# Hybrid transformer block: gated linear attention, convolution, pooling and MLP

A Trainium2 kernel in raw Bass, and a series of changes to it. Each change is traced through the code, then its result is given.

The kernel keeps its activations in SBUF and forms each large product on TensorE from high and low parts, adding high-by-high, high-by-low and low-by-high terms in PSUM. At the start, ScalarE squares the input blocks and VectorE sums the first seven squares. TensorE computes four pairs of modulation jobs, `modulation_rows` and `modulation_turned`, which alternate between the two banks of `sm`. ScalarE's `copy_rows` and VectorE's `modulation` empty those banks and produce `ab1`; ScalarE then applies `ab1` to the normalized blocks and writes `a_hi` and `c_hi`, and VectorE's `low1` writes the remainders that `first_products` consumes. Pool scales some blocks and splits the streamed weights. All ordering between engines comes from explicit semaphores such as `small_done`, `small_free`, `ab_made`, `h1_hi` and `h1_lo`.

## The inputs

The reference program's inputs, by name, type and shape:

~~~text
x: float32 [1, 1024, 1024]
c: float32 [1, 1024]
ctx: float32 [1, 256, 1024]
c_ctx: float32 [1024]
w_mod: float32 [1, 1024, 6144]
b_mod: float32 [1, 6144]
norm1_w: float32 [1, 1024]
norm2_w: float32 [1, 1024]
w_in: float32 [1, 1024, 2592]
gla_gate_w: float32 [1, 2, 16, 256]
gla_gate_b: float32 [1, 2, 256]
gla_norm_w: float32 [1, 128]
conv_w: float32 [1, 3, 256]
pool_w: float32 [1, 4, 64, 64]
pool_scale: float32 [1, 256]
w_out: float32 [1, 1024, 1024]
w_mlp1: float32 [1, 1024, 4096]
w_mlp2: float32 [1, 4096, 1024]
final_norm_w: float32 [1024]
~~~

## The kernel

This version passes the check below. Parts that the changes do not touch are left out, as marked.

~~~python
from contextlib import ExitStack
import concourse.bass as bass
from concourse import mybir
F32 = mybir.dt.float32
F32R = mybir.dt.float32r
U8 = mybir.dt.uint8
U32 = mybir.dt.uint32
ALU = mybir.AluOpType
ACT = mybir.ActivationFunctionType
P = 128
D = 1024
KT = D // P
N = 1024
NC = 256
NA = N + NC
HALF = 512
HEADS, DK, DV = 4, 64, 128
CH = 64
NCH = N // CH
TT = N // P
SEG = 64
NSEG = N // SEG
PADW = SEG + 16
WINDOWS = (2, 4, 8, 16)
RANK = 16
TAU = 16.0
EPS = 1e-6
NFC = 4
CK = D
KIB = 1024
PROJ = ["V0", "V1", "V2", "V3", "K0", "K1", "Q0", "Q1", "P0", "P1", "CC0", "CH0", "CB0",
        "R0", "R1", "CC1", "CH1", "R2", "R3", "CB1"]
NPROJ = len(PROJ)
MAIN = ["G", "V0", "g0", "V1", "g1", "V2", "g2", "V3", "g3"] + PROJ[4:]
M_OF = {name: m for m, name in enumerate(MAIN)}
M_OUT = len(MAIN)
M_MLP = M_OUT + KT
T_OUT = NPROJ
T_MLP = T_OUT + KT
NSTREAM = T_MLP + 2 * NFC * KT
LO_H2 = KT
LO_HID = LO_H2 + 2 * KT
PLAN = {}
def put(tile, slot, *job):
    PLAN.setdefault((tile, slot), []).append(job)
def put_all(first, step, *jobs):
    for n, job in enumerate(jobs):
        put((first + step * n) // KT, (first + step * n) % KT, *job)
# ... lines 49 to 55 left out
HEAD_AT = (9 * 8 + 5, 11 * 8, 13 * 8 + 1, 14 * 8 + 6)
UPD_AT = (0, 0, 11 * 8 + 2, 12 * 8)
CHAIN_AT = (7 * 8 + 1, 9 * 8 - 2, 11 * 8 + 7, 12 * 8 + 7)
# ... lines 59 to 73 left out
IN_GATES = ((0, 1), (2, 3, 4), (5, 6, 7), (8, 9, 10))
MOD_SLOT = {41 + 5 * _i // 2: 11 + _i for _i in range(21)}
# ... lines 76 to 79 left out
MIX_ORDER = [0, 1, 6, 7, 4, 2, 3, 5]
NORM1_DVE = 5
GROUPS = 3
ROWS = 32 * GROUPS
H_ORDER = (4, 5, 6, 7, 0, 1, 2, 3)
H2_POOL = ((6,), (6, 0, 3))
H2_DVE = tuple(tuple(k for k in H_ORDER if k not in H2_POOL[half]) for half in range(2))
OUT_DVE = 5
OUT_ORDER = (0, 1, 5, 2, 3, 6, 4, 7)
BANKED = ("vt", "kt", "kc", "cs", "u", "A", "ns", "pl", "md")
SMALL = [(_name, _j) for _j in range(KT // 2) for _name in ("rows", "turn")]
# ... lines 91 to 93 left out
S_OF = {job: s for s, job in enumerate(SMALL)}
COLS = {}
# ... lines 96 to 101 left out
NSMALL = _at
NFIRST = COLS["inv"][0]
def hybrid_trunk(nc, wstream, wg_in, wm1, wm2, xt, ct, small_in, gw_in, out):
    ctx = ExitStack()
    with ctx:
        cursor = [(nc.sbuf_base + 63) // 64 * 64]
        def at(name, shape, dt, offset):
            return nc.alloc_sbuf_tensor_at(name, shape, dt, offset=offset)
        def area(nbytes):
            start = cursor[0]
            cursor[0] += (nbytes + 31) // 32 * 32
            assert cursor[0] <= nc.sbuf_usable_end, cursor
            return start
# ... lines 115 to 117 left out
        HA = area(64 * KIB)
# ... lines 119 to 122 left out
        def col(name, rows=P):
            a, b = COLS[name]
            return small[0:rows, a:b]
        def one_col(name, i, rows=slice(0, P)):
            return small[rows, COLS[name][0] + i:COLS[name][0] + i + 1]
# ... lines 128 to 134 left out
        STATE = area(4 * P * 4)
        state = at("state", [P, HEADS, DV], F32, STATE)
        wg_parts = at("wg_parts", [P, KT, 4 * RANK], F32R, STATE)
        PM = area(NSEG * PADW)
        pmask = at("pmask", [P, NSEG, PADW], U8, PM)
        wg = at("wg", [P, KT, 32], F32, PM)
        EARLY = area(4 * KIB)
# ... lines 142 to 149 left out
        ZB = area(16 * KIB)
        ZC = area(16 * KIB)
        ZA = area(16 * KIB)
        ZD = area(8 * KIB)
        ZE = area(16 * KIB)
        ZT = area(16 * KIB)
        ZF = cursor[0]
# ... lines 157 to 191 left out
        X = at("X", [P, KT, N], F32, ZB)
        h_hi = at("h_hi", [P, KT, N], F32R, ZA)
        h_lo = at("h_lo", [P, KT, N], F32R, ZA + 32 * KIB)
        ZG = ZA + 64 * KIB
# ... lines 196 to 201 left out
        main = ctx.enter_context(nc.psum_tensor("main", [P, 2, N], F32))
        ob = ctx.enter_context(nc.psum_tensor("ob", [P, N], F32))
        sm = ctx.enter_context(nc.psum_tensor("sm", [P, 2, HALF], F32))
        def sem(name):
            return ctx.enter_context(nc.semaphore(name))
# ... lines 207 to 285 left out
        def chain(eng, s):
            count = [0]
            def link(ins):
                count[0] += 1
                ins.then_inc(s, 1)
                eng.wait_ge(s, count[0])
            return link
        def main_freed(m):
            return main_free[m % 2], m // 2 + 1
        def ctx_freed(m):
            return ctx_free[m % 2], m // 2 + 1
        def small_freed(s):
            return small_free[s % 2], s // 2 + 1
        def stream_free(t):
            return M_OF[PROJ[t]] + 1 if t < NPROJ else M_OUT + t - NPROJ + 1
        def chunks_of(n):
            return range(8 * (n // 2) + n % 2, 8 * (n // 2) + 8, 2)
        def xg_count(k, half):
            return k + 1 if k < KT - 2 else KT - 1 + 2 * half + k - (KT - 2)
        def by_tile(ap):
            return ap.rearrange("p (t e) -> p t e", e=DV)
        def y_gla(h):
            return vtok[:, :, h * DV:(h + 1) * DV]
        def mix_block(k):
            if k < 4:
                return y_gla(k), by_tile
            return (yconv[:, k - 4, :] if k < 6 else ypool[:, k - 6, :]), (lambda ap: ap)
        def mix_parts(k):
            n = MIX_ORDER.index(k)
            return (early_hi[:, n, :], early_lo[:, n, :]) if n < 2 else (a_hi[:, k, :], a_lo[:, k, :])
# ... lines 316 to 319 left out
            def load_wmod(j):
                sp.dma_start(wmod[j][:, :, :].rearrange("p k c -> p (k c)"), wm1[j]).then_inc(wmod_loaded[j], 16)
            def load_tile(t):
                if t >= 2:
                    sp.wait_ge(split_done, t - 1)
                sp.dma_start(raw[:, t % 2, :, :].rearrange("p k c -> p (k c)"), wstream[t]).then_inc(raw_loaded[t % 2], 16)
            def load_mod(n):
                if n >= 2:
                    sp.wait_ge(mod_taken, n - 1)
                sp.dma_start(mbuf[:, n % 2, :], wm2[n // KT, n % KT]).then_inc(mbuf_loaded[n % 2], 16)
# ... lines 330 to 370 left out
        def _(pool):
# ... lines 372 to 380 left out
            def split(b, n, linked):
                pool.tensor_tensor(w_hi[:, b, :, :], raw[:, b, :, :], ones.unsqueeze(1).broadcast_to([P, KT, P]),
                                   ALU.mult).then_inc(linked, 1)
                pool.wait_ge(linked, n)
                pool.tensor_tensor(w_lo[:, b, :, :], raw[:, b, :, :], w_hi[:, b, :, :].bitcast(F32),
                                   ALU.subtract).then_inc(split_done, 1)
            for t in range(NPROJ):
# ... lines 388 to 391 left out
                if PROJ[t] == "P0":
                    pool.wait_ge(small_done, S_OF[("cs", 1)] + 1)
                    pool.wait_ge(gate_exp, HEADS)
                    pool.memset(a_f[:, :, :], 0.0)
# ... lines 396 to 408 left out
                if t == 0:
                    pool.wait_ge(rs1_made, 1)
                    for k in range(NORM1_DVE, KT):
                        pool.tensor_tensor(xs[:, k, :], xs[:, k, :], rs1[:, :], ALU.mult).then_inc(x_scaled_pool, 1)
                    pool.wait_ge(wg_split, 1)
                    link(pool.memset(pmask[:, :, :], 1))
                    pool.memset(pmask[:, :, 0], 0).then_inc(masks_made, 1)
            for t in (T_OUT, T_OUT + 1):
                pool.wait_ge(raw_loaded[t % 2], 16 * (t // 2 + 1))
                pool.wait_ge(tile_done, stream_free(t - 2))
                split(t % 2, t + 1, hi_made)
            def split_pairs(first, last):
                with pool.Fori(first, last) as i:
                    for b in range(2):
                        pool.wait_ge(raw_loaded[b], i * 16 + 16)
                        pool.wait_ge(tile_done, i * 2 + (b - 2 + M_OUT - T_OUT + 1))
                        split(b, i * 2 + (b + 1), hi_made)
            split_pairs(T_OUT // 2 + 1, T_MLP // 2)
            def scale_blocks(half):
                cols = slice(half * HALF, (half + 1) * HALF)
                pool.wait_ge(rs2_made, half + 1)
                for k in H2_POOL[half]:
                    pool.wait_ge(xg_made, xg_count(k, half))
                    pool.tensor_tensor(xg[:, k, cols], xg[:, k, cols], rs2[:, cols], ALU.mult).then_inc(h2_scaled_pool, 1)
# ... lines 433 to 445 left out
        def _(pe):
            def of_a(k):
                return a_hi[:, k, :], a_lo[:, k, :]
            def of_h(k):
                return h_hi[:, k, :], h_lo[:, k, :]
            def product(bank, slot, parts, order=range(KT), ready=None, after=None):
                for n, k in enumerate(order):
                    if ready is not None:
# ... lines 454 to 462 left out
                ins.then_inc(tile_done, 1)
            def half_product(bank, slot, parts, half, order=range(KT), ready=None, within=None):
                for n, k in enumerate(order):
                    if ready is not None:
# ... lines 467 to 475 left out
            def squares_summed(acc_made, nth, s_out, half):
                pe.wait_ge(acc_made, KT + half)
                cols = slice(half * HALF, (half + 1) * HALF)
                pe.matmul(sm[:, half, :], ones, acc2[:, cols], start=True, stop=False)
                pe.wait_ge(sq_last, 2 * nth + half + 1)
                pe.matmul(sm[:, half, :], ones, sq2[:, cols], start=False, stop=True).then_inc(s_out, 1)
            def context_product(m, w_h, w_l, rows):
                for k in range(KT):
                    for w, x, begin, end in ((w_h, c_hi, k == 0, False), (w_h, c_lo, False, False),
# ... lines 485 to 487 left out
                return ins
            def modulation_rows(j):
                s = S_OF[("rows", j)]
                if s >= 2:
                    pe.wait_ge(*small_freed(s - 2))
                pe.wait_ge(wmod_loaded[j], 16)
                for k in range(KT):
                    g = k % GROUPS
                    ins = pe.matmul(sm[32 * g:32 * g + 32, s % 2, :], silu_wide[:, k, :], wmod[j][:, k, :],
                                    start=(k < GROUPS), stop=(k >= KT - GROUPS))
                ins.then_inc(small_done, 1)
            def modulation_turned(j):
                s = S_OF[("turn", j)]
                if s >= 2:
                    pe.wait_ge(*small_freed(s - 2))
                pe.wait_ge(*small_freed(S_OF[("rows", j)]))
                for q in range(4):
                    ins = pe.matmul(sm[:, s % 2, 2 * q:2 * q + 2], mrow[:, j % 2, q * P:(q + 1) * P], fold[0:ROWS, :],
                                    start=True, stop=True)
                ins.then_inc(small_done, 1)
            pe.wait_ge(c_ready, 1)
            pe.wait_ge(small_in_done, 16)
            for squares, ready, n in ((acc1, acc1_made, KT - 1), (sq1[:, (KT - 1) % 2, :], sq1_made, KT)):
# ... lines 511 to 520 left out
            def begin_small(job):
                s = S_OF[job]
                pe.wait_ge(*small_freed(s - 2))
                return s % 2
            def v_to_tokens(h, i):
# ... lines 526 to 529 left out
                for q in range(4 if i < 2 else 2):
                    ins = pe.transpose(sm[:, b, q * P:(q + 1) * P], vtmp[:, (4 * i + q) * P:(4 * i + q + 1) * P], ident)
                ins.then_inc(small_done, 1)
            def k_to_tokens(h, i):
                b = begin_small(("kt", h, i))
                pe.wait_ge(*main_freed(M_OF[f"K{h // 2}"]))
                for q in range(4):
                    ins = pe.transpose(sm[:, b, q * P:(q + 1) * P], ku[:, h, (4 * i + q) * P:(4 * i + q + 1) * P], ident)
                ins.then_inc(small_done, 1)
            def kc_to_tokens(p):
                b = begin_small(("kc", p))
                pe.wait_ge(*ctx_freed(M_OF[f"K{p}"]))
                for hh in range(2):
                    for q in range(2):
                        ins = pe.transpose(sm[:, b, (2 * hh + q) * P:(2 * hh + q + 1) * P],
                                           kuc[:, 2 * p + hh, q * P:(q + 1) * P], ident)
                ins.then_inc(small_done, 1)
            def context_state(p):
                b = begin_small(("cs", p))
                pe.wait_ge(*small_freed(S_OF[("kc", p)]))
                pe.wait_ge(*small_freed(S_OF[("vt", 3, 2)]))
                for hh in range(2):
                    h = 2 * p + hh
                    for q, v in enumerate((vct0, vct1)):
                        ins = pe.matmul(sm[:, b, hh * DV:(hh + 1) * DV], kctok[:, h, q, :], v[:, h * DV:(h + 1) * DV],
                                        start=(q == 0), stop=(q == 1))
                ins.then_inc(small_done, 1)
            def updates(h, n):
                b = begin_small(("u", h, n))
                for i in range(2):
                    pe.wait_ge(*small_freed(S_OF[("kt", h, i)]))
                    pe.wait_ge(*small_freed(S_OF[("vt", 3, i)]))
                rows = slice((n % 2) * CH, (n % 2 + 1) * CH)
                for q, c in enumerate(chunks_of(n)):
                    ins = pe.matmul(sm[:, b, q * DV:(q + 1) * DV], ktok[rows, h % 2, c // 2, :],
                                    vtok[rows, c // 2, h * DV:(h + 1) * DV], start=True, stop=True)
                ins.then_inc(small_done, 1)
            def scores(h, i, d):
                b = begin_small(("A", h, i, d))
                rows = slice(d * DK, (d + 1) * DK)
                pe.wait_ge(*main_freed(M_OF[f"Q{h // 2}"]))
                for q in range(4):
                    t = slice((4 * i + q) * P, (4 * i + q + 1) * P)
                    ins = pe.matmul(sm[:, b, q * P:(q + 1) * P], ku[rows, h, t], qe[rows, h, t], start=True, stop=True)
                ins.then_inc(small_done, 1)
            def outputs(h, i):
                pe.wait_ge(states_decayed, 2 * h + i + 1)
# ... lines 577 to 591 left out
            def head_sums(h, i):
                b = begin_small(("ns", h, i))
                pe.wait_ge(sqo_made, h + 1)
                pe.matmul(sm[:, b, :], ones, sqo[:, i * HALF:(i + 1) * HALF], start=True, stop=True).then_inc(small_done, 1)
            def pool_product(i, half):
                b = begin_small(("pl", i, half))
# ... lines 598 to 600 left out
                pe.matmul(sm[:, b, :], small[:, a:a + P], ypool[:, i, half * HALF:(half + 1) * HALF],
                          start=True, stop=True).then_inc(small_done, 1)
            def mod_product(g):
                b = begin_small(("md", g))
                pe.wait_ge(mod_taken, KT * (g + 1))
                for j in range(KT):
                    ins = pe.matmul(sm[:, b, j:j + 1], macc[:, j * P:(j + 1) * P], ones[:, 0:1], start=True, stop=True)
                ins.then_inc(small_done, 1)
            jobs = {"vt": v_to_tokens, "kt": k_to_tokens, "kc": kc_to_tokens, "cs": context_state, "u": updates,
                    "A": scores, "O": outputs, "ns": head_sums, "pl": pool_product, "md": mod_product}
            def gate_products(j):
                m = M_OF[f"g{j}"]
                pe.wait_ge(*main_freed(m - 2))
                pe.wait_ge(*ctx_freed(m - 2))
                if j == 0:
                    pe.wait_ge(*main_freed(M_OF["G"]))
                    pe.wait_ge(*ctx_freed(M_OF["G"]))
                    pe.wait_ge(z_copied, 2)
                    pe.wait_ge(gw_split, 1)
                pe.matmul(ob[:, (m % 2) * HALF:(m % 2) * HALF + NC], gw_parts[:, j, :], zsb[:, N:NA], start=True, stop=True)
                for half in range(2):
                    ins = pe.matmul(main[:, m % 2, half * HALF:(half + 1) * HALF], gw_parts[:, j, :],
                                    zsb[:, half * HALF:(half + 1) * HALF], start=True, stop=True)
                ins.then_inc(tile_done, 1)
            def first_products(k):
                pe.wait_ge(h1_lo, k + 1)
                begin, end = k == 0, k == KT - 1
                def both(m, rows, w, x, c, b, e):
                    for half in range(2):
                        pe.matmul(main[rows, m, half * HALF:(half + 1) * HALF], w,
                                  x[:, k, half * HALF:(half + 1) * HALF], start=b, stop=e)
                    return pe.matmul(ob[rows, m * HALF:m * HALF + NC], w, c[:, k, :], start=b, stop=e)
                steps = [lambda: both(0, slice(0, 4 * RANK), wg_parts[:, k, :], a_hi, c_hi, begin, end),
                         lambda: both(0, slice(0, 2 * RANK), wg_parts[:, k, 0:2 * RANK], a_lo, c_lo, False, False)]
                for step in reversed(steps) if end else steps:
                    ins = step()
                if end:
                    ins.then_inc(tile_done, 1)
                for w, x, c, b, e in ((w_hi, a_hi, c_hi, begin, False), (w_hi, a_lo, c_lo, False, False),
                                      (w_lo, a_hi, c_hi, False, end)):
                    ins = both(1, slice(0, P), w[:, 0, k, :], x, c, b, e)
                if end:
                    ins.then_inc(tile_done, 1)
            pe.wait_ge(wg_split, 1)
            pe.wait_ge(split_done, 1)
            first_products(0)
            modulation_rows(2)
            modulation_turned(2)
            first_products(1)
            modulation_rows(3)
            modulation_turned(3)
            for k in range(2, KT):
                first_products(k)
            gate_products(0)
            for t, name in enumerate(PROJ[1:], 1):
                m = M_OF[name]
                pe.wait_ge(split_done, t + 1)
                if m <= M_OF["K1"]:
                    pe.wait_ge(*ctx_freed(m - 2))
                    context_product(m, lambda k: w_hi[:, t % 2, k, :], lambda k: w_lo[:, t % 2, k, :], P)
                pe.wait_ge(*main_freed(m - 2))
                def small_jobs(k, t=t):
                    for job in PLAN.get((t, k), ()):
                        if job[0] in jobs:
                            jobs[job[0]](*job[1:])
                product(m % 2, t % 2, of_a, after=small_jobs)
                small_jobs(KT - 1)
                if name in ("V1", "V2", "V3"):
                    gate_products(int(name[1]))
            def out_pair(m_free, t_ready, first):
# ... lines 671 to 673 left out
                    def mixed(n, k):
                        pe.wait_ge(lo_made, n + 1)
# ... lines 676 to 687 left out
            last_pair(KT // 2 - 1 + (M_OUT - 2) // 2 + 1, T_OUT + KT - 1, acc2_made, 0, sums2_done, mix_parts, MIX_ORDER)
            def mlp_pair(parts, m_free, t_ready, ready=None):
                for b in range(2):
                    pe.wait_ge(split_done, t_ready + b)
                    pe.wait_ge(main_free[1 - b], m_free + b)
                    product(1 - b, b, parts, ready=ready if b == 0 else None)
            free0, ready0 = (M_MLP - 2) // 2 + 1, T_MLP + 1
            def normed(half, n):
                pe.wait_ge(lo_made, LO_H2 + half * KT + n + 1)
# ... lines 697 to 705 left out
            def second(base, pairs=KT // 2):
                def squared(n, k):
                    pe.wait_ge(lo_made, base + (LO_HID + n + 1 - KT // 2))
                mlp_pair(of_a, base + free0, base * 2 + ready0, squared)
                with pe.Fori(1, pairs) as i:
                    mlp_pair(of_a, i + base + free0, i * 2 + (base * 2 + ready0))
# ... lines 712 to 723 left out
        def _(act):
            act.preload_act_table_set("natural_log_exp_and_others")
            link = chain(act, act_chain)
            def rsqrt(dst, src, width, s_out, free=None):
                ins = act.activation(dst, src, ACT.Ln, bias=col("eps"), scale=1.0 / width)
                if free is None:
                    link(ins)
                else:
                    ins.then_inc(free[0], 1)
                    act.wait_ge(*free)
                ins = act.activation(dst, dst, ACT.Exp, scale=-0.5)
                return ins if s_out is None else ins.then_inc(s_out, 1)
            act.wait_ge(small_in_done, 16)
            act.activation(csig[:, :], col("cc"), ACT.Exp, scale=-1.0).then_inc(c_exp, 1)
            act.wait_ge(ctx_loaded, 16)
            def copy_rows(j):
                s = S_OF[("rows", j)]
                act.wait_ge(small_done, s + 1)
                if j >= 2:
                    act.wait_ge(small_done, S_OF[("turn", j - 2)] + 1)
                act.activation(mrow[:, j % 2, :], sm[0:ROWS, s % 2, :], ACT.Copy).then_inc(small_free[s % 2], 1)
            for k in range(KT):
                act.wait_ge(x_loaded[k], 16)
                if k >= 2:
                    act.wait_ge(acc1_made, k - 1)
                act.activation(sq1[:, k % 2, :], xs[:, k, :], ACT.Square).then_inc(sq1_made, 1)
            act.wait_ge(sums1_done, 1)
            rsqrt(rs1[:, 0:N], main[:, 1, :], D, None)
            rsqrt(rs1[:, N:NA], ob[:, HALF:HALF + NC], D, rs1_made)
            copy_rows(0)
            copy_rows(1)
            for k in range(KT):
                if k < NORM1_DVE:
                    act.wait_ge(x_scaled, k + 1)
                else:
                    act.wait_ge(x_scaled_pool, k - NORM1_DVE + 1)
                act.wait_ge(ab_made, k // 2 + 1)
                act.activation(xs[:, k, 0:N], xs[:, k, 0:N], ACT.Identity, bias=ab1[:, k, 0:1], scale=ab1[:, k, 2:3])
                act.activation(xs[:, k, N:NA], xs[:, k, N:NA], ACT.Identity, bias=ab1[:, k, 1:2],
                               scale=ab1[:, k, 3:4]).then_inc(h1_made, 1)
                act.wait_ge(h1_made, k + 1)
                act.activation(a_hi[:, k, :], xs[:, k, 0:N], ACT.Copy)
                act.activation(c_hi[:, k, :], xs[:, k, N:NA], ACT.Copy).then_inc(h1_hi, 1)
                if k in (0, 2):
                    copy_rows(2 + k // 2)
                if k == 4:
                    act.wait_ge(gw_loaded, 16)
                    act.activation(gw_parts[0:64, :, :], gw[0:64, :, :], ACT.Copy)
                    act.activation(gw_parts[96:128, :, :], gw[96:128, :, :], ACT.Copy)
                    act.activation(gw_hi[64:96, :, :], gw[64:96, :, :], ACT.Copy).then_inc(gw_rounded, 1)
            def v_to_tokens(h, i):
                s = S_OF[("vt", h, i)]
                act.wait_ge(small_done, s + 1)
                if i < 2:
                    act.activation(vtok[:, 4 * i:4 * i + 4, h * DV:(h + 1) * DV],
                                   sm[:, s % 2, :].rearrange("p (t e) -> p t e", t=4), ACT.Copy).then_inc(small_free[s % 2], 1)
                else:
                    act.activation(vct0[:, h * DV:(h + 1) * DV], sm[:, s % 2, 0:DV], ACT.Copy)
                    act.activation(vct1[:, h * DV:(h + 1) * DV], sm[:, s % 2, DV:2 * DV], ACT.Copy).then_inc(small_free[s % 2], 1)
            def k_to_tokens(h, i):
                s = S_OF[("kt", h, i)]
                act.wait_ge(small_done, s + 1)
                act.activation(ktok[:, h % 2, 4 * i:4 * i + 4, :], sm[:, s % 2, :].rearrange("p (t e) -> p t e", t=4),
                               ACT.Copy).then_inc(small_free[s % 2], 1)
            def kc_to_tokens(p):
                s = S_OF[("kc", p)]
                act.wait_ge(small_done, s + 1)
                act.activation(kctok[:, 2 * p:2 * p + 2, :, :], sm[:, s % 2, :].rearrange("p (h q e) -> p h q e", h=2, q=2),
                               ACT.Copy).then_inc(small_free[s % 2], 1)
            def updates(h, n):
                s = S_OF[("u", h, n)]
                if n == 0:
                    act.wait_ge(*small_freed(S_OF[("cs", h // 2)]))
                    if h >= 2:
                        act.wait_ge(o_done, 2 * (h - 1))
                    act.activation(tst[0:DK, h % 2, 0, :], state[0:DK, h, :], ACT.Copy)
                    act.activation(tst[DK:P, h % 2, NCH - 1, :], state[DK:P, h, :], ACT.Copy)
                act.wait_ge(small_done, s + 1)
                src = sm[:, s % 2, :].rearrange("p (q e) -> p q e", q=4)
                c = chunks_of(n)
# ... lines 804 to 807 left out
            def decay_states(h, i):
                act.wait_ge(states_made, 2 * (NCH - 1) * (h + 1))
                for n in range(8 * i, 8 * i + 8):
                    ins = act.activation(tst[:, h % 2, n, :], tst[:, h % 2, n, :], ACT.Copy, scale=decay[:, h, n:n + 1])
                ins.then_inc(states_decayed, 1)
# ... lines 813 to 815 left out
                    act.wait_ge(summed, 2)
                    if h >= 1:
                        act.wait_ge(y_normed, h)
                    act.activation(sqo[:, :], ob[:, :], ACT.Square).then_inc(sqo_made, 1)
            def head_sums(h, i):
                s = S_OF[("ns", h, i)]
                act.wait_ge(small_done, s + 1)
                half = slice(i * HALF, (i + 1) * HALF)
                rsqrt(rso[:, half], sm[:, s % 2, :], DV, rso_made, small_freed(s))
            def pool_product(i, half):
                s = S_OF[("pl", i, half)]
                act.wait_ge(small_done, s + 1)
                act.activation(ypool[:, i, half * HALF:(half + 1) * HALF], sm[:, s % 2, :], ACT.Copy,
                               scale=one_col("ps", i)).then_inc(small_free[s % 2], 1)
            jobs = {"vt": v_to_tokens, "kt": k_to_tokens, "kc": kc_to_tokens, "u": updates, "mx": decay_states, "O": outputs,
                    "ns": head_sums, "pl": pool_product}
            def after_g():
                act.wait_ge(tile_done, 1)
                act.activation(zsb[0:32, 0:N], main[0:32, 0, :], ACT.Copy)
                act.activation(zsb[0:32, N:NA], ob[0:32, 0:NC], ACT.Copy).then_inc(z_copied, 1)
            def after_v(h, m):
                if h >= 1:
                    act.wait_ge(small_done, S_OF[("vt", h - 1, 2)] + 1)
                act.activation(vtmp[:, N:NA], ob[:, (m % 2) * HALF:(m % 2) * HALF + NC], ACT.Copy).then_inc(ctx_free[m % 2], 1)
                if h == 0:
                    act.wait_ge(z_copied, 1)
                    act.activation(zsb[64:96, :], zsb[0:32, :].bitcast(F32), ACT.Copy).then_inc(z_copied, 1)
                act.activation(vtmp[:, 0:N], main[:, m % 2, :], ACT.Copy).then_inc(main_free[m % 2], 1)
            def gates(j):
                m = M_OF[f"g{j}"]
                act.wait_ge(gate_min, j + 1)
                act.activation(t2[:, 0:N], main[:, m % 2, :], ACT.Abs, bias=one_col("gb", j)).then_inc(main_free[m % 2], 1)
                act.activation(t2[:, N:NA], ob[:, (m % 2) * HALF:(m % 2) * HALF + NC], ACT.Abs,
                               bias=one_col("gb", j)).then_inc(ctx_free[m % 2], 1)
                act.wait_ge(*main_freed(m))
                act.wait_ge(*ctx_freed(m))
                link(act.activation(t2[:, :], t2[:, :], ACT.Exp, scale=-1.0))
                act.activation(t2[:, :], t2[:, :], ACT.Ln, bias=col("one")).then_inc(gate_log, 1)
            def decays(j):
                act.wait_ge(gate_dif, j + 1)
# ... lines 856 to 871 left out
            def after_r(h, m):
# ... lines 873 to 876 left out
                link(act.activation(rsig[:, :], rsig[:, :], ACT.Exp, scale=-1.0))
                act.activation(rsig[:, :], rsig[:, :], ACT.Ln, bias=col("one")).then_inc(r_log, 1)
            def sigmoid(h):
                act.wait_ge(r_min, h + 1)
                act.activation(rsig[:, :], rsig[:, :], ACT.Exp).then_inc(r_sig, 1)
# ... lines 882 to 921 left out
                def square_half(k, half, s_out):
                    cols = slice(half * HALF, (half + 1) * HALF)
                    act.activation(sq2[:, cols], X[:, k, cols], ACT.Square).then_inc(s_out, 1)
                def scale_half(k, half):
                    if nth == 0:
                        cols = slice(half * HALF, (half + 1) * HALF)
                        act.activation(xg[:, k, cols], X[:, k, cols], ACT.Copy, scale=gain2[:, k:k + 1]).then_inc(xg_made, 1)
# ... lines 929 to 956 left out
            def early_highs():
                for k in H_ORDER[:4]:
                    high(0, k)
                act.wait_ge(tile_done, M_OUT + KT)
                high(0, H_ORDER[4])
            def late_highs():
                for k in H_ORDER[5:]:
                    high(0, k)
# ... lines 965 to 976 left out
                hidden(c)
            hidden(NFC - 1)
            act.wait_ge(lo_made, LO_HID + NFC * KT)
            def scale_out(half):
                cols = slice(half * HALF, (half + 1) * HALF)
                for k in range(OUT_DVE, KT):
                    act.wait_ge(out_scaled, half * (KT - OUT_DVE) + k - OUT_DVE + 1)
                    act.activation(X[:, k, cols], X[:, k, cols], ACT.Copy, scale=one_col("fw", k)).then_inc(out_made_act, 1)
            residual_squares(M_MLP + (2 * NFC - 1) * KT, acc3_made, sq3_made, 1, sums3_done, rs3_made,
                             lambda: scale_out(0), lambda: None)
            scale_out(1)
        @block.vector
        def _(dve):
            link = chain(dve, dve_chain)
            tt, ts, stt = dve.tensor_tensor, dve.tensor_scalar, dve.scalar_tensor_tensor
            dve.wait_ge(c_exp, 1)
            link(ts(csig[:, :], csig[:, :], 1.0, None, ALU.add))
            link(dve.reciprocal(csig[:, :], csig[:, :]))
            tt(silu_c[:, :], csig[:, :], col("cc"), ALU.mult)
            dve.wait_ge(wide_cleared, 1)
            tt(silu_wide[:, :, 0:2], csig[:, :].rearrange("p (k v) -> p k v", v=2),
               col("cc").rearrange("p (k v) -> p k v", v=2), ALU.mult)
            link(tt(fold[:, :], ident[:, 0:2], ident[:, 32:34], ALU.add))
            tt(fold[:, :], fold[:, :], ident[:, 64:66], ALU.add).then_inc(c_ready, 1)
            def modulation(j):
                s = S_OF[("turn", j)]
                dve.wait_ge(small_done, s + 1)
                for q in range(2):
                    i = 2 * j + q
                    ts(ab1[:, i, 0:2], sm[:, s % 2, 4 * q:4 * q + 2], one_col("bmod", i), None, ALU.add)
                    ins = ts(ab1[:, i, 2:4], sm[:, s % 2, 4 * q + 2:4 * q + 4], one_col("bmod", KT + i), 1.0, ALU.add, ALU.add)
                ins.then_inc(small_free[s % 2], 1)
                dve.wait_ge(*small_freed(s))
                ts(ab1[:, 2 * j, 2:4], ab1[:, 2 * j, 2:4], one_col("n1", 2 * j), None, ALU.mult)
                ts(ab1[:, 2 * j + 1, 2:4], ab1[:, 2 * j + 1, 2:4], one_col("n1", 2 * j + 1), None, ALU.mult).then_inc(ab_made, 1)
            for k in range(KT - 1):
                dve.wait_ge(sq1_made, k + 1)
                if k == 0:
                    ins = dve.tensor_copy(acc1[:, :], sq1[:, 0, :])
                else:
                    ins = tt(acc1[:, :], acc1[:, :], sq1[:, k % 2, :], ALU.add)
                ins.then_inc(acc1_made, 1)
                dve.wait_ge(acc1_made, k + 1)
            def low1(k):
                dve.wait_ge(h1_hi, k + 1)
                if k >= KT // 2:
                    dve.wait_ge(small_done, S_OF[("rows", 3)] + 1)
                tt(a_lo[:, k, :], xs[:, k, 0:N], a_hi[:, k, :].bitcast(F32), ALU.subtract)
                tt(c_lo[:, k, :], xs[:, k, N:NA], c_hi[:, k, :].bitcast(F32), ALU.subtract).then_inc(h1_lo, 1)
            dve.wait_ge(rs1_made, 1)
            def scale1(k):
                tt(xs[:, k, :], xs[:, k, :], rs1[:, :], ALU.mult).then_inc(x_scaled, 1)
            scale1(0)
            scale1(1)
            modulation(0)
            scale1(2)
            low1(0)
            scale1(3)
            modulation(1)
            low1(1)
            scale1(4)
            low1(2)
            modulation(2)
            low1(3)
            low1(4)
            modulation(3)
            low1(5)
            low1(6)
            dve.wait_ge(gw_rounded, 1)
            tt(gw_parts[64:96, :, :], gw[64:96, :, :], gw_hi[64:96, :, :].bitcast(F32), ALU.subtract).then_inc(gw_split, 1)
            low1(KT - 1)
            dve.wait_ge(tile_done, 1)
            dve.tensor_copy(zsb[96:128, 0:N], main[32:64, 0, :])
            dve.tensor_copy(zsb[96:128, N:NA], ob[32:64, 0:NC])
            dve.wait_ge(z_copied, 1)
            tt(zsb[32:64, 0:N], main[0:32, 0, :], zsb[0:32, 0:N].bitcast(F32), ALU.subtract).then_inc(main_free[0], 1)
            tt(zsb[32:64, N:NA], ob[0:32, 0:NC], zsb[0:32, N:NA].bitcast(F32), ALU.subtract).then_inc(ctx_free[0], 1)
            def context_state(p):
                s = S_OF[("cs", p)]
                dve.wait_ge(small_done, s + 1)
                dve.tensor_copy(state[:, 2 * p:2 * p + 2, :], sm[:, s % 2, 0:2 * DV].rearrange("p (h e) -> p h e", h=2)).then_inc(small_free[s % 2], 1)
                dve.wait_ge(*small_freed(s))
            def chain_states(h, part):
                if part == 0:
                    for i in (2, 3):
                        dve.wait_ge(*small_freed(S_OF[("u", h, i)]))
                steps = (NCH - 1) // 3
                for q in range(steps * part, steps * (part + 1)):
                    for d, (c, step) in enumerate(((q, 1), (NCH - 1 - q, -1))):
# ... lines 1066 to 1069 left out
                        stt(out=tst[rows, h % 2, c + step, :], in0=tst[rows, h % 2, c, :], scalar=decay[rows, h, c:c + 1],
                            in1=tst[rows, h % 2, c + step, :], op0=ALU.mult, op1=ALU.add).then_inc(states_made, 1)
            def scores(h, i, d):
                s = S_OF[("A", h, i, d)]
                dve.wait_ge(small_done, s + 1)
                dve.wait_ge(masks_loaded, 16)
                dst, mask = ((a_f, "maskf"), (a_b, "maskb"))[d]
# ... lines 1077 to 1079 left out
                if d == 1:
                    if 2 * h + i >= 1:
                        dve.wait_ge(o_done, 2 * h + i)
                    tt(a_sum[:, :, :], a_f[:, :, :], a_b[:, :, :], ALU.add).then_inc(a_ready, 1)
                    dve.wait_ge(a_ready, 2 * h + i + 1)
            def head_sums(h, i):
                if i == 1:
                    dve.wait_ge(rso_made, 2 * (h + 1))
                    tt(y_gla(h), by_tile(ob[:, :]), by_tile(rso[:, :]), ALU.mult).then_inc(y_normed, 1)
                    dve.wait_ge(y_normed, h + 1)
            def mod_product(g):
                s = S_OF[("md", g)]
                dve.wait_ge(small_done, s + 1)
                a = COLS["bmod"][0] + (2 + g) * KT
                tt(mods[:, g, :], sm[:, s % 2, 0:KT], small[:, a:a + KT], ALU.add).then_inc(small_free[s % 2], 1)
                dve.wait_ge(*small_freed(s))
                if g == 2:
                    link(stt(out=gain2[:, :], in0=mods[:, 2, :], scalar=1.0, in1=col("n2"), op0=ALU.add, op1=ALU.mult))
            jobs = {"cs": context_state, "ch": chain_states, "A": scores, "ns": head_sums, "md": mod_product}
            def gates(j):
# ... lines 1100 to 1117 left out
                tt(ku[b, j, :], t2[b, 0:N], t1[b, 0:N], ALU.subtract)
                tt(kuc[b, j, :], t2[b, N:NA], t1[b, N:NA], ALU.subtract).then_inc(gate_dif, 1)
                dve.wait_ge(gate_dif, j + 1)
            def add_modulation(n):
                g, k = n // KT, n % KT
                dve.wait_ge(mbuf_loaded[n % 2], 16 * (n // 2 + 1))
                if k == 0:
                    if g >= 1:
                        dve.wait_ge(small_done, S_OF[("md", g - 1)] + 1)
                    ins = ts(macc[:, :], mbuf[:, n % 2, :], silu_c[:, 2 * k:2 * k + 1], None, ALU.mult)
                else:
# ... lines 1129 to 1132 left out
            def halves(p):
                return [(2 * p + hh, slice(hh * DK, (hh + 1) * DK), slice(d * DK, (d + 1) * DK))
                        for hh in range(2) for d in range(2)]
# ... lines 1136 to 1143 left out
            def after_q(p, m):
                for h, rows, place in halves(p):
                    ins = stt(out=qe[place, h, :], in0=main[rows, m % 2, :], scalar=float(DK) ** -0.5,
                              in1=qe[place, h, :], op0=ALU.mult, op1=ALU.mult)
                ins.then_inc(main_free[m % 2], 1)
            def after_p(i, m):
# ... lines 1150 to 1158 left out
                for r in range(2):
                    rows, w = slice(64 * r, 64 * r + 64), WINDOWS[2 * i + r]
                    last = tt(y[rows], cpad[rows, :, 8 + w // 2:8 + w // 2 + SEG], cpad[rows, :, 8 - w // 2:8 - w // 2 + SEG],
                              ALU.subtract)
                last.then_inc(summed, 1)
            def after_ch(i, m):
                dve.wait_ge(*main_freed(M_OF[f"CC{i}"]))
# ... lines 1166 to 1173 left out
            def after_cb(i, m):
                tt(yconv[:, i, :], main[:, m % 2, :], yconv[:, i, :], ALU.mult).then_inc(main_free[m % 2], 1)
# ... lines 1176 to 1188 left out
            def low_mix(n):
                dve.wait_ge(mix_hi, n + 1)
                src, shape = mix_block(MIX_ORDER[n])
                hi, lo = mix_parts(MIX_ORDER[n])
                tt(shape(lo), src, shape(hi.bitcast(F32)), ALU.subtract).then_inc(lo_made, 1)
# ... lines 1194 to 1215 left out
            def residual(m0, g, acc_made, sq_made, nth, between, after):
                dve.memset(acc2[:, :], 0.0).then_inc(acc_made, 1)
                dve.wait_ge(acc_made, 1)
                def add(i, b):
                    dve.wait_ge(tile_done, i * 2 + (m0 + b + 1))
                    xk = X[:, bass.ds(i * 2 + b, 1), :]
                    stt(out=xk, in0=main[:, 1 - b:2 - b, :], scalar=mods[:, g, bass.ds(i * 2 + b, 1)], in1=xk,
                        op0=ALU.mult, op1=ALU.add).then_inc(main_free[1 - b], 1)
                    dve.wait_ge(sq_made, i * 2 + (b + 1))
                    tt(acc2[:, :], acc2[:, :], sq2[:, :], ALU.add).then_inc(acc_made, 1)
                    dve.wait_ge(acc_made, i * 2 + (b + 2))
                with dve.Fori(0, KT // 2 - 1) as i:
                    for b in range(2):
                        add(i, b)
                def add_half(k, half, s_out):
                    cols = slice(half * HALF, (half + 1) * HALF)
                    stt(out=X[:, k, cols], in0=main[:, (k + 1) % 2, cols], scalar=mods[:, g, k:k + 1], in1=X[:, k, cols],
                        op0=ALU.mult, op1=ALU.add).then_inc(s_out, 1)
                def sum_half(half):
                    cols = slice(half * HALF, (half + 1) * HALF)
                    dve.wait_ge(sq_made, KT - 1 + half)
                    tt(acc2[:, cols], acc2[:, cols], sq2[:, cols], ALU.add).then_inc(acc_made, 1)
                dve.wait_ge(half_done, 2 * nth + 1)
                add_half(KT - 2, 0, res_half)
# ... lines 1240 to 1251 left out
            def scale(half, k):
                cols = slice(half * HALF, (half + 1) * HALF)
                dve.wait_ge(xg_made, xg_count(k, half))
                tt(xg[:, k, cols], xg[:, k, cols], rs2[:, cols], ALU.mult).then_inc(h2_scaled, 1)
            def low(half, n):
# ... lines 1257 to 1259 left out
                stt(out=h_lo[:, k, cols], in0=xg[:, k, cols], scalar=mods[:, 1, k:k + 1],
                    in1=h_hi[:, k, cols].bitcast(F32), op0=ALU.add, op1=ALU.subtract).then_inc(lo_made, 1)
            def first_blocks():
                dve.wait_ge(rs2_made, 1)
                for k in H2_DVE[0][:2]:
                    scale(0, k)
            def next_blocks():
                for n, k in enumerate(H2_DVE[0][2:5]):
                    scale(0, k)
                    low(0, n)
                low(0, 3)
# ... lines 1271 to 1311 left out
def kernel(**inputs):
# ... lines 1313 to 1316 left out
    def tiles(w):
        return w.reshape(KT, P, -1, P).transpose(2, 1, 0, 3).reshape(-1, P, KT * P)
    def by_feature(v):
        return v.reshape(-1, P).T
# ... lines 1321 to 1372 left out
    args = [nc.dram_tensor(k, v.shape, mybir.dt.from_np(v.dtype), kind="ExternalInput").ap() for k, v in arrays.items()]
    out = nc.dram_tensor("out", (KT, P, N), F32, kind="ExternalOutput").ap()
# ... lines 1375 to 1378 left out
~~~

## The check

Each version is built for the chip and then run in the instruction-level simulator with its race detector on. The run must end, and the outputs must be finite and agree with the reference within bounds. A version can fail by a data race (a PSUM bank conflict among them), a semaphore race, a deadlock, NaN or inf, wrong values, a read of memory that it has not written, or a refusal by the build. The simulator fills memory that was never written with NaN and refuses most reads of bytes that still belong to an earlier tile.

## Change 1, to the kernel above

~~~diff
--- before.py
+++ after.py
@@ -831,6 +831,7 @@
                     "ns": head_sums, "pl": pool_product}
             def after_g():
                 act.wait_ge(tile_done, 1)
+                act.wait_ge(h1_made, KT)
                 act.activation(zsb[0:32, 0:N], main[0:32, 0, :], ACT.Copy)
                 act.activation(zsb[0:32, N:NA], ob[0:32, 0:NC], ACT.Copy).then_inc(z_copied, 1)
             def after_v(h, m):
@@ -992,12 +993,7 @@
             dve.wait_ge(c_exp, 1)
             link(ts(csig[:, :], csig[:, :], 1.0, None, ALU.add))
             link(dve.reciprocal(csig[:, :], csig[:, :]))
-            tt(silu_c[:, :], csig[:, :], col("cc"), ALU.mult)
-            dve.wait_ge(wide_cleared, 1)
-            tt(silu_wide[:, :, 0:2], csig[:, :].rearrange("p (k v) -> p k v", v=2),
-               col("cc").rearrange("p (k v) -> p k v", v=2), ALU.mult)
-            link(tt(fold[:, :], ident[:, 0:2], ident[:, 32:34], ALU.add))
-            tt(fold[:, :], fold[:, :], ident[:, 64:66], ALU.add).then_inc(c_ready, 1)
+            tt(silu_c[:, :], csig[:, :], col("cc"), ALU.mult).then_inc(c_ready, 1)
             def modulation(j):
                 s = S_OF[("turn", j)]
                 dve.wait_ge(small_done, s + 1)
@@ -1008,7 +1004,7 @@
                 ins.then_inc(small_free[s % 2], 1)
                 dve.wait_ge(*small_freed(s))
                 ts(ab1[:, 2 * j, 2:4], ab1[:, 2 * j, 2:4], one_col("n1", 2 * j), None, ALU.mult)
-                ts(ab1[:, 2 * j + 1, 2:4], ab1[:, 2 * j + 1, 2:4], one_col("n1", 2 * j + 1), None, ALU.mult).then_inc(ab_made, 1)
+                link(ts(ab1[:, 2 * j + 1, 2:4], ab1[:, 2 * j + 1, 2:4], one_col("n1", 2 * j + 1), None, ALU.mult))
             for k in range(KT - 1):
                 dve.wait_ge(sq1_made, k + 1)
                 if k == 0:
@@ -1017,31 +1013,31 @@
                     ins = tt(acc1[:, :], acc1[:, :], sq1[:, k % 2, :], ALU.add)
                 ins.then_inc(acc1_made, 1)
                 dve.wait_ge(acc1_made, k + 1)
+                if k == 3:
+                    modulation(0)
             def low1(k):
                 dve.wait_ge(h1_hi, k + 1)
-                if k >= KT // 2:
-                    dve.wait_ge(small_done, S_OF[("rows", 3)] + 1)
+                dve.wait_ge(small_done, S_OF[("rows", 2 + k // 4)] + 1)
                 tt(a_lo[:, k, :], xs[:, k, 0:N], a_hi[:, k, :].bitcast(F32), ALU.subtract)
                 tt(c_lo[:, k, :], xs[:, k, N:NA], c_hi[:, k, :].bitcast(F32), ALU.subtract).then_inc(h1_lo, 1)
+            modulation(1)
             dve.wait_ge(rs1_made, 1)
-            def scale1(k):
-                tt(xs[:, k, :], xs[:, k, :], rs1[:, :], ALU.mult).then_inc(x_scaled, 1)
-            scale1(0)
-            scale1(1)
-            modulation(0)
-            scale1(2)
-            low1(0)
-            scale1(3)
-            modulation(1)
-            low1(1)
-            scale1(4)
-            low1(2)
-            modulation(2)
-            low1(3)
-            low1(4)
-            modulation(3)
-            low1(5)
-            low1(6)
+            last = tt(xs[:, 0, :], xs[:, 0, :], rs1[:, :], ALU.mult)
+            for j in range(KT):
+                if j < NORM1_DVE:
+                    link(last)
+                else:
+                    dve.wait_ge(x_scaled_pool, j - NORM1_DVE + 1)
+                if j in (2, 5):
+                    modulation(2 + j // 4)
+                ts(xs[:, j, N:NA], xs[:, j, N:NA], ab1[:, j, 3:4], ab1[:, j, 1:2], ALU.mult, ALU.add)
+                ts(xs[:, j, 0:N], xs[:, j, 0:N], ab1[:, j, 2:3], ab1[:, j, 0:1], ALU.mult, ALU.add).then_inc(h1_made, 1)
+                if j >= 2:
+                    low1(j - 1)
+                if j < NORM1_DVE - 1:
+                    last = tt(xs[:, j + 1, :], xs[:, j + 1, :], rs1[:, :], ALU.mult)
+                if j == 0:
+                    low1(0)
             dve.wait_ge(gw_rounded, 1)
             tt(gw_parts[64:96, :, :], gw[64:96, :, :], gw_hi[64:96, :, :].bitcast(F32), ALU.subtract).then_inc(gw_split, 1)
             low1(KT - 1)
~~~

VectorE now applies the ab1 affine to xs, calls modulation earlier, and signals c_ready after silu_c without its silu_wide and fold steps; after_g gains a wait on h1_made. Two things are to be checked: whether every count awaited on small_done, x_scaled and ab_made can be reached in the new order, and whether silu_wide and fold hold their values before TensorE reads them.

`SMALL` orders the jobs rows 0, turn 0, rows 1 and so on, so `modulation(0)` waits for `small_done` of 2. The diff calls it inside VectorE's summing loop after the step at k of 3, when `acc1_made` is 4. The second count is `modulation_turned(0)`, which waits for `small_free[0]` of 1, released by `copy_rows(0)`. ScalarE issues `copy_rows(0)` after all eight squares. Its square at k of 6 waits for `acc1_made` of 5, which VectorE's step at k of 4 gives, and that step stands behind `modulation(0)`. VectorE waits on TensorE, and TensorE, which needs `acc1_made` of 7 before it issues `modulation_rows(0)`, and ScalarE both wait on VectorE.

The diff also drops `.then_inc(x_scaled, 1)` and `.then_inc(ab_made, 1)` while ScalarE's normalization loop keeps both waits. That loop lies behind the stuck square, so this fault would be met later.

`modulation_rows` reads `silu_wide` and `modulation_turned` reads `fold`, and VectorE's writes of both are removed. `modulation_rows(0)`, the first read of `silu_wide`, and the read of `fold` behind it both follow TensorE's wait for `acc1_made` of 7, which never passes. The deadlock comes first.

Verdict: it deadlocks.

Result: the version deadlocked.

~~~text
DeadlockException: Deadlock detected!
simulate(): machine quiescent with 54 timeline(s) still parked — deadlock:
  core 0 I-143: parked on SemWait { wait: SyncWait { sync_type: semaphore, id: 131, ant_name: Some("split_done"), wait_mode: sem_ge_imm, wait_value: Some(2), wait_reg: None }, receive_overhead_ns: 0 }
  core 0 I-325: parked on SemWait { wait: SyncWait { sync_type: semaphore, id: 148, ant_name: Some("rs1_made"), wait_mode: sem_ge_imm, wait_value: Some(1), wait_reg: None }, receive_overhead_ns: 35 }
  core 0 I-326: parked on DeviceAcquire { device: Engine { engine: Pool, component: WAIT_STAGE }, role: OTHER, parts: DeviceParts { mask: 65535, mode: 0 } }
  core 0 I-327: parked on DeviceAcquire { device: Engine { engine: Pool, component: WAIT_STAGE }, role: OTHER, parts: DeviceParts { mask: 65535, mode: 0 } }
[cut]
~~~

## Change 2, to the kernel above

~~~diff
--- before.py
+++ after.py
@@ -751,7 +751,6 @@
             rsqrt(rs1[:, 0:N], main[:, 1, :], D, None)
             rsqrt(rs1[:, N:NA], ob[:, HALF:HALF + NC], D, rs1_made)
             copy_rows(0)
-            copy_rows(1)
             for k in range(KT):
                 if k < NORM1_DVE:
                     act.wait_ge(x_scaled, k + 1)
@@ -761,6 +760,8 @@
                 act.activation(xs[:, k, 0:N], xs[:, k, 0:N], ACT.Identity, bias=ab1[:, k, 0:1], scale=ab1[:, k, 2:3])
                 act.activation(xs[:, k, N:NA], xs[:, k, N:NA], ACT.Identity, bias=ab1[:, k, 1:2],
                                scale=ab1[:, k, 3:4]).then_inc(h1_made, 1)
+                if k in (1, 3, 5):
+                    copy_rows((k + 1) // 2)
                 act.wait_ge(h1_made, k + 1)
                 act.activation(a_hi[:, k, :], xs[:, k, 0:N], ACT.Copy)
                 act.activation(c_hi[:, k, :], xs[:, k, N:NA], ACT.Copy).then_inc(h1_hi, 1)
@@ -831,6 +832,7 @@
                     "ns": head_sums, "pl": pool_product}
             def after_g():
                 act.wait_ge(tile_done, 1)
+                act.wait_ge(h1_made, KT)
                 act.activation(zsb[0:32, 0:N], main[0:32, 0, :], ACT.Copy)
                 act.activation(zsb[0:32, N:NA], ob[0:32, 0:NC], ACT.Copy).then_inc(z_copied, 1)
             def after_v(h, m):
@@ -1019,8 +1021,7 @@
                 dve.wait_ge(acc1_made, k + 1)
             def low1(k):
                 dve.wait_ge(h1_hi, k + 1)
-                if k >= KT // 2:
-                    dve.wait_ge(small_done, S_OF[("rows", 3)] + 1)
+                dve.wait_ge(small_done, S_OF[("rows", 1 if k < KT // 2 else 3)] + 1)
                 tt(a_lo[:, k, :], xs[:, k, 0:N], a_hi[:, k, :].bitcast(F32), ALU.subtract)
                 tt(c_lo[:, k, :], xs[:, k, N:NA], c_hi[:, k, :].bitcast(F32), ALU.subtract).then_inc(h1_lo, 1)
             dve.wait_ge(rs1_made, 1)
~~~

The change replaces the early copy_rows(1) with copy_rows calls at k of 1, 3 and 5, adds a wait on h1_made to after_g, and makes every low1 wait on small_done. Two things are to be checked: whether low1 writes a_lo only after modulation_rows has read any wmod bytes it shares, and whether ScalarE's copy_rows calls take and release each rows result once, in the order TensorE produces them.

The rows jobs have indices 0, 2, 4 and 6 in `S_OF`, so `low1` now waits for `small_done` of 3 when k is below 4 and of 7 from 4 upward. Count 3 includes `modulation_rows(1)` and count 7 includes `modulation_rows(3)`. `low1(0)` thus follows the reads of `wmod[0]` and `wmod[1]`, and the upper half follows all four; this place does not stop the kernel.

ScalarE keeps `if k in (0, 2):` with `copy_rows(2 + k // 2)` beside the new calls, so after `copy_rows(0)` its order is 2, 1, 3, 2, 3. At k of 0, `copy_rows(2)` waits for `small_done` of 5. Rows 0, turn 0 and rows 1 bring it to 3. `modulation_turned(1)` and `modulation_rows(2)` both wait for `small_free[0]` of 2, and only `copy_rows(0)` has released, giving 1. The next release is `copy_rows(1)` at k of 1, behind the stuck wait on ScalarE. The circle is closed, and VectorE's `modulation(1)`, needing 4, stops too.

Six releases for four results are a second fault, but k of 0 stops the kernel before any repeated copy.

Verdict: it deadlocks.

Result: the version deadlocked.

~~~text
DeadlockException: Deadlock detected!
simulate(): machine quiescent with 29 timeline(s) still parked — deadlock:
  core 0 I-145: parked on SemWait { wait: SyncWait { sync_type: semaphore, id: 152, ant_name: Some("h1_lo"), wait_mode: sem_ge_imm, wait_value: Some(8), wait_reg: None }, receive_overhead_ns: 0 }
  core 0 I-338: parked on SemWait { wait: SyncWait { sync_type: semaphore, id: 132, ant_name: Some("tile_done"), wait_mode: sem_ge_imm, wait_value: Some(2), wait_reg: None }, receive_overhead_ns: 35 }
  core 0 I-340: parked on DeviceAcquire { device: Engine { engine: Pool, component: WAIT_STAGE }, role: OTHER, parts: DeviceParts { mask: 65535, mode: 0 } }
  core 0 I-342: parked on DeviceAcquire { device: Engine { engine: Pool, component: WAIT_STAGE }, role: OTHER, parts: DeviceParts { mask: 65535, mode: 0 } }
[cut]
~~~

## Change 3, to the kernel above

This one passes the check and is taken as given; a later change starts from it.

~~~diff
--- before.py
+++ after.py
@@ -751,7 +751,6 @@
             rsqrt(rs1[:, 0:N], main[:, 1, :], D, None)
             rsqrt(rs1[:, N:NA], ob[:, HALF:HALF + NC], D, rs1_made)
             copy_rows(0)
-            copy_rows(1)
             for k in range(KT):
                 if k < NORM1_DVE:
                     act.wait_ge(x_scaled, k + 1)
@@ -761,11 +760,11 @@
                 act.activation(xs[:, k, 0:N], xs[:, k, 0:N], ACT.Identity, bias=ab1[:, k, 0:1], scale=ab1[:, k, 2:3])
                 act.activation(xs[:, k, N:NA], xs[:, k, N:NA], ACT.Identity, bias=ab1[:, k, 1:2],
                                scale=ab1[:, k, 3:4]).then_inc(h1_made, 1)
+                if k in (1, 3, 5):
+                    copy_rows((k + 1) // 2)
                 act.wait_ge(h1_made, k + 1)
                 act.activation(a_hi[:, k, :], xs[:, k, 0:N], ACT.Copy)
                 act.activation(c_hi[:, k, :], xs[:, k, N:NA], ACT.Copy).then_inc(h1_hi, 1)
-                if k in (0, 2):
-                    copy_rows(2 + k // 2)
                 if k == 4:
                     act.wait_ge(gw_loaded, 16)
                     act.activation(gw_parts[0:64, :, :], gw[0:64, :, :], ACT.Copy)
@@ -1019,8 +1018,7 @@
                 dve.wait_ge(acc1_made, k + 1)
             def low1(k):
                 dve.wait_ge(h1_hi, k + 1)
-                if k >= KT // 2:
-                    dve.wait_ge(small_done, S_OF[("rows", 3)] + 1)
+                dve.wait_ge(small_done, S_OF[("rows", 1 if k < KT // 2 else 3)] + 1)
                 tt(a_lo[:, k, :], xs[:, k, 0:N], a_hi[:, k, :].bitcast(F32), ALU.subtract)
                 tt(c_lo[:, k, :], xs[:, k, N:NA], c_hi[:, k, :].bitcast(F32), ALU.subtract).then_inc(h1_lo, 1)
             dve.wait_ge(rs1_made, 1)
~~~

## Change 4, to the kernel above

~~~diff
--- before.py
+++ after.py
@@ -1019,8 +1019,6 @@
                 dve.wait_ge(acc1_made, k + 1)
             def low1(k):
                 dve.wait_ge(h1_hi, k + 1)
-                if k >= KT // 2:
-                    dve.wait_ge(small_done, S_OF[("rows", 3)] + 1)
                 tt(a_lo[:, k, :], xs[:, k, 0:N], a_hi[:, k, :].bitcast(F32), ALU.subtract)
                 tt(c_lo[:, k, :], xs[:, k, N:NA], c_hi[:, k, :].bitcast(F32), ALU.subtract).then_inc(h1_lo, 1)
             dve.wait_ge(rs1_made, 1)
~~~

The change removes from low1 the wait on small_done for the rows job of index 3, which applied from k of 4 onward. Two things are to be checked: whether the h1_hi count that low1(4) awaits is reached only after copy_rows(3) has seen small_done, and whether that small_done count covers every modulation_rows read of wmod bytes that a_lo shares.

ScalarE's loop gives one `.then_inc(h1_hi, 1)` per k. After that line, at k of 0 and 2, stands `copy_rows(2 + k // 2)`, so `copy_rows(3)` sits between the third increment and the fourth. Its wait is for `small_done` of `S_OF[("rows", 3)] + 1`, which is 7. `low1(4)` waits for `h1_hi` of 5, and increments four and five belong to activations issued behind that wait. VectorE therefore reaches `low1(4)` to `low1(7)` only once `small_done` is at least 7. Taking a wait away adds no dependency, so no cycle arises.

`SMALL` alternates rows and turn for j of 0 to 3. Turn 3 needs the release of `copy_rows(3)`, so the first seven counts are rows 0 to 3 and turn 0 to 2. `modulation_rows` puts its increment on the last of eight matmuls reading `wmod[j]`, and the Trainium skill's page "TensorE: Matmul & The Clock Gate" says matmuls start and end in program order. Count 7 thus closes all 32 reads of the four tiles, whichever of their bytes `a_lo` shares.

Verdict: it passes the check.

Result: the version passed the check.

## Change 5, on top of change 3

~~~diff
--- before.py
+++ after.py
@@ -641,15 +641,16 @@
                     ins = both(1, slice(0, P), w[:, 0, k, :], x, c, b, e)
                 if end:
                     ins.then_inc(tile_done, 1)
+            modulation_rows(2)
             pe.wait_ge(wg_split, 1)
             pe.wait_ge(split_done, 1)
             first_products(0)
-            modulation_rows(2)
             modulation_turned(2)
+            modulation_rows(3)
             first_products(1)
-            modulation_rows(3)
+            first_products(2)
             modulation_turned(3)
-            for k in range(2, KT):
+            for k in range(3, KT):
                 first_products(k)
             gate_products(0)
             for t, name in enumerate(PROJ[1:], 1):
~~~

The change moves modulation_rows(2) ahead of TensorE's waits on wg_split and split_done, modulation_rows(3) ahead of first_products(1), and modulation_turned(3) behind first_products(2). Two things are to be checked: whether the h1_lo count that first_products(2) awaits can be reached before modulation_turned(3) runs, and whether the small_free count that modulation_rows(2) awaits can be reached before first_products(0) runs.

`first_products(2)` waits for `h1_lo` of 3, which `low1(2)` gives. Up to there VectorE's waits on `small_done` are 2 in `modulation(0)`, 4 in `modulation(1)` and 3 in each `low1`. The `h1_hi` of 3 comes from ScalarE at k of 2, which needs `copy_rows(1)`, count 3, and `ab_made` of 2. Jobs 0 to 3 supply all of this. `modulation_turned(3)` makes count 8, awaited by `modulation(3)`, after `low1(4)`. Turn 3 itself needs `modulation(2)` and `copy_rows(3)`, counts 6 and 7, from turn 2 and rows 3 issued earlier.

`modulation_rows(2)` has s of 4 and waits for `small_free[0]` of 2, released by `copy_rows(0)` and `copy_rows(1)`. The latter runs at k of 1 on `x_scaled` of 2, `ab_made` of 1 and `small_done` of 3. `scale1(1)`, `modulation(0)` and rows 1 give these without `h1_lo`, so TensorE passes this wait ahead of `first_products(0)`. Its other wait, `wmod_loaded[2]` of 16, comes from `load_wmod(2)`, which holds no wait of its own.

In the version it starts from, `low1(0)` writes before rows 2 reads and `low1(1)` before rows 3 reads, so those bytes are disjoint and the earlier reads are safe.

Verdict: it passes the check.

Result: the version passed the check.
